# A change to a kernel

A Trainium2 kernel in raw Bass. Each change is traced through the code before it is run; then its result is given, and at the end why.

## The inputs

From the reference program:

~~~python
D_MODEL = 2048
BATCH = 1
SEQ = 256
DEPTH = 2
A_WIDTH = D_MODEL // 2
B_WIDTH = D_MODEL - A_WIDTH
A_GROUPS = 8
A_GROUP_DIM = A_WIDTH // A_GROUPS
CHUNK = 128
CONV_WIDTH = 3
ATTN_HEAD_DIM = 128
ATTN_HEADS = D_MODEL // ATTN_HEAD_DIM
DILATED_BRANCHES = ((128, 1), (512, 4), (2048, 16))
ATTN_BLOCK = 128
ROPE_THETA = 10000.0
FFN_DIM = 4 * D_MODEL
N_EVEN = (DEPTH + 1) // 2
N_ODD = DEPTH // 2
RMS_EPS = 1e-6
LN_EPS = 1e-5
ROPE_DIM = 64
Q_BLOCK = 128
NORM_EPS = 1e-6
NEG_INF = -1e30
DA_HEADS = 4
DA_QK_DIM = 64
DA_V_DIM = 128
DA_WIDTH = DA_HEADS * DA_V_DIM
DA_SUBLN_EPS = 1e-5
SW_HEADS = 16
SW_KV_HEADS = 2
SW_HEAD_DIM = 64
SW_WINDOW = 128
SW_WIDTH = SW_HEADS * SW_HEAD_DIM
SW_KV_WIDTH = SW_KV_HEADS * SW_HEAD_DIM
MLA_HEADS = 4
MLA_NOPE_DIM = 128
MLA_ROPE_DIM = 64
MLA_V_DIM = 128
MLA_Q_RANK = 512
MLA_KV_RANK = 512
MLA_WIDTH = MLA_HEADS * MLA_V_DIM
D_MIX = DA_WIDTH + SW_WIDTH + MLA_WIDTH
D_IN = 5952
_drawn_inputs = setup_inputs
def setup_inputs(seed=0):
    out = dict(first_inputs(seed))
    for name, value in second_inputs(seed + 1).items():
        if name != "x":
            out[name + "_2"] = value
    return out
def setup_inputs(seed=0):
    import zlib
    import numpy as np
    out = dict(_drawn_inputs(seed))
    spreads = {}
    factors = {'pre_norm_w_2': 3.189,
     'post_norm_w_2': 4.845,
     'diff_lambda_q1_2': 3.382,
     'diff_lambda_k1_2': 3.653,
     'diff_lambda_q2_2': 8.0,
     'diff_lambda_k2_2': 4.761,
     'diff_subln_w_2': 8.0,
     'sink_logits_2': 7.836,
     'mla_q_norm_w_2': 8.0,
     'mla_kv_norm_w_2': 8.0}
    for name, (base, spread) in spreads.items():
        noise = np.random.default_rng([zlib.crc32(name.encode()), seed]).standard_normal(out[name].shape)
        drawn = base * np.exp(spread * noise) if base else spread * noise
        out[name] = jnp.asarray(drawn.astype(out[name].dtype))
    for name, factor in factors.items():
        out[name] = (out[name] * factor).astype(out[name].dtype)
    return out
~~~

## The kernel

This version passes the check below. Parts that the changes do not touch are left out, as marked.

~~~python
import math
import numpy as np
import concourse.bass as bass
from concourse import mybir
from contextlib import ExitStack
F32 = mybir.dt.float32
F32R = mybir.dt.float32r
I32 = mybir.dt.int32
ACT = mybir.ActivationFunctionType
ALU = mybir.AluOpType
AXIS_X = mybir.AxisListType.X
P = 128
TOKENS = 256
TB = TOKENS // P
D = 2048
KB = D // P
UNITS = 16
LAYERS = 2
# ... lines 19 to 25 stand in the diff
DA_HEADS, SW_BLOCKS, MLA_HEADS = 4, 8, 4
N_MIX0 = 5 * A_BLOCKS
N_OUT = KB
# ... lines 29 to 39 left out
C_QKV = C_MLP0 + N_MLP
# ... lines 41 to 47 left out
LOADED = CHUNKS + AHEAD
# ... lines 49 to 54 left out
PARTED = 2
PARTED_GROUPS = [(2, 1), (3, 1)] + [(b, 2) for b in range(4, KB, 2)] + [(0, 2)]
LATE = 4
LATENT = 4
# ... lines 59 to 70 left out
N_COLS = LAM_INIT + 2 * LAYERS
# ... lines 72 to 75 left out
def build(nc, stream, x_t, columns, lambdas, w_spatial, b_spatial, positions, tables, out):
    ctx = ExitStack()
    with ctx:
        def sb(name, shape, dt=F32):
            return ctx.enter_context(nc.sbuf_tensor(name, shape, dt))
        sems = {}
        def sem(name):
            if name not in sems:
                sems[name] = ctx.enter_context(nc.semaphore(name))
            return sems[name]
        with nc.sbuf_tensor("raw", [P, 4, UNITS * P], F32) as raw:
# ... lines 87 to 89 left out
        with nc.sbuf_tensor("finished", [P, TB, D], F32) as finished:
            pass
        xs = sb("xs", [P, KB, 2, TOKENS], F32R)
        with nc.sbuf_tensor("x_squares", [P, KB, TOKENS], F32) as x_squares:
# ... lines 94 to 96 left out
        with nc.sbuf_tensor("branch", [P, KB, TOKENS], F32) as branch:
            pass
        with nc.sbuf_tensor("latent", [P, 2 * LATENT, 2, TOKENS], F32R) as latent:
# ... lines 100 to 104 left out
        col = sb("col", [P, N_COLS])
# ... lines 106 to 114 left out
        rope_s = sb("rope_s", [P, 2, TOKENS])
# ... lines 116 to 123 left out
        scale_pre = sb("scale_pre", [P, TOKENS])
# ... lines 125 to 146 left out
        minus_half = sb("minus_half", [P, TB])
        def neg_max(bank, t=None):
            return small[:, 2 * bank:2 * bank + 2] if t is None else small[:, 2 * bank + t:2 * bank + t + 1]
        def denom(bank, t=None):
            return small[:, 4 + 2 * bank:6 + 2 * bank] if t is None else small[:, 4 + 2 * bank + t:5 + 2 * bank + t]
        def inverse(bank, t=None):
# ... lines 153 to 159 left out
        subln_gain, neg_sinks, unused = small[:, 38:40], small[:, 40:72], small[:, 72:74]
        def psum_bank(name):
            return ctx.enter_context(nc.psum_tensor(name, [P, 512], F32))
        acc = [psum_bank(f"acc{i}") for i in range(4)]
        score = [psum_bank(f"score{i}") for i in range(2)]
        head_out = psum_bank("head_out")
        extra = psum_bank("extra")
        final_banks = [(score[0], score[1]), (head_out, acc[0]), (acc[1], acc[2]), (extra, acc[3])]
        landed = [sem(f"landed_{s}") for s in range(4)]
        high_ready, low_ready = sem("high_ready"), sem("low_ready")
        product_done, summed = sem("product_done"), sem("summed")
# ... lines 171 to 178 left out
        def column(i):
            return dyn_col(col, i)
# ... lines 181 to 184 left out
        block = ctx.enter_context(nc.Block())
        @block.sync
        def _(sp):
# ... lines 188 to 199 stand in the diff
            sp.dma_start(gate[:, :].bitcast(I32), positions).then_inc(sem("positions_landed"), 16)
            sp.dma_start(lam_vectors, lambdas).then_inc(sem("lambdas_landed"), 16)
            group = 1
            for m, c in enumerate(SECTIONS):
                with sp.Fori(group, c // 4) as i:
                    for s in range(4):
                        sp.wait_ge(product_done, 4 * i + (s - 3))
                        load(4 * i + s, s)
                for s in range(4):
                    if s == 2:
                        sp.wait_ge(sem("low_passed"), m + 1)
                    else:
                        sp.wait_ge(product_done, c + s - 3)
                    load(c + s, s)
                group = c // 4 + 1
            with sp.Fori(group, LOADED // 4) as i:
                for s in range(4):
                    sp.wait_ge(product_done, 4 * i + (s - 3))
                    load(4 * i + s, s)
            for c in range(LOADED - LOADED % 4, LOADED):
                sp.wait_ge(product_done, c - 3)
                load(c, c % 4)
            for i in range(FINAL_GROUPS):
                g, n = i // TB, i % TB
                sp.wait_ge(sem("token_rows_ready"), i + 1)
                sp.dma_start(out[:, n, g * 4 * P:(g + 1) * 4 * P], finished[:, n, g * 4 * P:(g + 1) * 4 * P])\
                    .then_inc(sem("out_written"), 16)
            sp.wait_ge(sem("out_written"), FINAL_GROUPS * 16)
        @block.tensor
        def _(pe):
            def high_unit(s, kt, x, bank=None):
                nc.tensor.matmul(acc[s if bank is None else bank][:, :], w_high[:, s, kt * P:(kt + 1) * P], x[:, kt, :, :],
                                 start=(kt == first_of[0]), stop=False, skip_group_check=True)
            first_of = [0]
# ... lines 234 to 250 stand in the diff
                pe.wait_ge(*(high or (high_ready, c + 1)))
                for a in units:
                    kt = KT_WIDE * i + a
                    if hooks and a in hooks:
                        hooks[a]()
                    for part in parts:
                        if xs_base is not None:
                            pe.wait_ge(sem("xs_ready" if part else "xs_high"), xs_base + kt + 1)
                        for n in range(TB):
                            mm = nc.tensor.matmul(acc[bank + n][:, :], x[:, kt, part, n * P:(n + 1) * P],
                                                  w_high[:, s, a * WIDE:(a + 1) * WIDE],
                                                  start=(kt == 0 and part == 0), stop=False, skip_group_check=True)
                return mm
            def wide_low(c, i, s, x, bank, units=range(KT_WIDE), low=None):
                pe.wait_ge(*(low or (low_ready, c + 1)))
# ... lines 266 to 272 left out
            def wide_product(c, i, s, x, bank, xs_base=None, hooks=None):
                wide_high(c, i, s, x, bank, xs_base=xs_base, hooks=hooks)
                wide_low(c, i, s, x, bank).then_inc(product_done, 1)
            def product_low_first(c, s, x):
                pe.wait_ge(low_ready, c + 1)
                pe.wait_ge(summed, c - 3)
# ... lines 279 to 285 left out
            def product_last(c, s, x, m):
                whole = acc[s][:, 0:TOKENS]
                pe.wait_ge(high_ready, c + 1)
                pe.wait_ge(summed, c - 3)
# ... lines 290 to 300 left out
            def product_first(c, n):
                pe.wait_ge(high_ready, c + 3)
# ... lines 303 to 309 left out
                pe.wait_ge(sem("xs_ready"), KB * n + 1)
# ... lines 311 to 315 left out
                    pe.wait_ge(sem("xs_ready"), KB * n + kt + 1)
# ... lines 317 to 321 left out
            def product_early(c, split0, late, order=None, hooks=None):
                order = order or list(range(KB))
                early = KB - late
                first_of[0] = order[0]
                for s in range(3):
                    pe.wait_ge(high_ready, c + s + 1)
                    pe.wait_ge(summed, c + s - 3)
# ... lines 329 to 350 left out
            def sum_over_features(part, done):
                column_sums(part, True, True).then_inc(sem(done), 1)
            def spread(r):
                pe.wait_ge(sem("root_ready"), r + 1)
                for n in range(TB):
                    mm = nc.tensor.matmul(extra[:, n * P:(n + 1) * P], root_of[:, n:n + 1].to_broadcast([P, P]), ident,
                                          start=True, stop=True, skip_group_check=True)
                mm.then_inc(sem("spread_done"), 1)
            def stat_pre(n, copied):
                pe.wait_ge(sem("scale_ready"), at(copied))
                pe.wait_ge(sem("square_added"), squares_pre(n) + KB)
                sum_over_features(sum_sq[:, :], "stat_done")
# ... lines 363 to 365 left out
            def stat_post(m, r):
                last_square(m)
                spread(r)
            def parted(c, n, a, k, n_token, bank):
                for part, w in ((0, w_high), (0, w_low), (1, w_high)):
                    mm = nc.tensor.matmul(bank[:, :], xs[:, KB - PARTED + a, part, n_token * P:(n_token + 1) * P],
# ... lines 372 to 394 stand in the diff
                            continue
                        wide_high(c + i, i, i, xs, bank, units=(a,), xs_base=KB * n - PARTED, parts=(0,))
# ... lines 397 to 404 stand in the diff
                for (lo, hi, t0) in ((0, P, 0), (P, COLS, P)):
                    for i, (q, k) in enumerate(pairs):
                        mm = nc.tensor.matmul(score[bank][:, lo:hi], q[:, t0:t0 + P], k[:, 0:hi - lo],
                                              start=(i == 0), stop=(i == len(pairs) - 1))
                mm.then_inc(sem("scores_done"), 1)
            def turn_prob(u, bank, count=1):
                pe.wait_ge(sem("prob_ready"), u + count)
                for lo, to in ((0, 0), (P, P), (2 * P, 2 * P)):
                    mm = nc.tensor.transpose(score[bank][:, to:to + P], prob[:, bank, lo:lo + P], ident)
                mm.then_inc(sem("prob_turned"), count)
            def turn_value(v, o):
                pe.wait_ge(sem("v_scaled"), v + 1)
                pe.wait_ge(sem("out_read"), at(o))
# ... lines 418 to 421 left out
            def weigh(u, bank, values, o, v=None, four=None, part=(0, P), count=1):
                pe.wait_ge(sem("prob_t_ready"), u + count)
                if v is not None:
                    pe.wait_ge(sem("v_ready"), v + 1)
                if four is not None:
                    pe.wait_ge(sem("v_four_ready"), TB * four + TB)
                pe.wait_ge(sem("out_read"), at(o))
# ... lines 429 to 472 left out
            for i, (a, b) in enumerate(FIRST_PIECES):
                last = b == KT_WIDE
                wide_high(0, 0, 0, xs, 0, units=range(a, b), high=None if last else (sem("first_high"), i + 1), xs_base=0)
                mm = wide_low(0, 0, 0, xs, 0, units=range(a, b), low=None if last else (sem("first_low"), i + 1))
# ... lines 477 to 490 left out
            def gating(j, first):
                c = A_BLOCKS + 4 * j
                if first:
                    pe.wait_ge(sem("av_copied"), TB)
# ... lines 495 to 498 left out
                if first:
                    pe.wait_ge(sem("av_copied"), 2 * TB)
# ... lines 501 to 505 left out
            out_section(C_OUT0, 0, 2, 0, order=[b for j in range(A_BLOCKS) for b in (A_BLOCKS + j, j)])
# ... lines 507 to 512 left out
            def dilated_weigh(hd):
                weigh(hd, hd % 2, v_four[:, :, hd % 4 * P:(hd % 4 + 1) * P], hd, four=hd // 4)
            for i in range(HEADS // 4):
# ... lines 516 to 522 stand in the diff
                        wide_product(c + j, j, j, xs, 2 - off)
                        if j == 0:
                            dilated_scores(before)
# ... lines 526 to 528 left out
                        if j == 2:
                            dilated_weigh(before)
                for g in range(4):
# ... lines 532 to 544 stand in the diff
            hd = HEADS - 1
            out_section(C_OUT1, 80, 2, 2, hooks={
                8: lambda: dilated_weigh(hd - 1), 20: lambda: dilated_scores(hd),
# ... lines 548 to 550 left out
            for l in range(LAYERS):
                c0, u0, o0, v0, r0 = C_LAYER2 + N_LAYER2 * l, 16 + 28 * l, 16 + 16 * l, 5 * l - DA_HEADS, 8 + 8 * l
                rot0 = 32 + 22 * l
                def diff_scores(hd):
                    def ready():
                        pe.wait_ge(sem("rotated"), rot0 + 2 * hd + 2)
                    for j in range(2):
                        a = j * (P // 2)
                        scores(u0 + 2 * hd + j, j, [(q_t[a:a + P // 2, :], k_t[a:a + P // 2, :])], ready)
                def diff_stat(hd):
                    pe.wait_ge(sem("head_squared"), DA_HEADS * l + hd + 1)
                    pe.wait_ge(sem("scale_ready"), 5 + 7 * l + hd)
                    sum_over_features(head_sq, "stat_done")
                def diff_turns(hd):
# ... lines 565 to 580 stand in the diff
                            diff_turns(hd - 1)
                        if j == 1 and hd > 1:
                            spread(r0 + hd - 1)
# ... lines 584 to 588 left out
                product(c, 0, xs)
                diff_stat(hd - 1)
                product(c + 1, 1, xs)
# ... lines 592 to 632 left out
                for i in range(N_LATENT):
                    hooks = {1: {14: lambda: window_turns(SW_BLOCKS - 1)}, LATENT + 2: {4: lambda: spread(r0 + 5)}}
# ... lines 635 to 674 left out
                for hd in range(MLA_HEADS):
                    hooks = {15: lambda: mla_scores(hd - 1)} if hd else {
# ... lines 677 to 693 left out
            def rows_of_h(i):
                g, n = i // TB, i % TB
                if i == 0:
                    pe.wait_ge(sem("prob_t_ready"), 16 + 28 * LAYERS)
                    pe.wait_ge(sem("out_read"), 16 + 16 * LAYERS)
                    pe.wait_ge(summed, CHUNKS - 1)
# ... lines 700 to 704 left out
            def rows_of_branch(i):
                g, n = i // TB, i % TB
                pe.wait_ge(sem("gained"), KB * (NORMS - 1) + max(4 * g + 4, KB if i == 3 else 0))
# ... lines 708 to 718 left out
        def _(act):
            def high(c, s, units=UNITS):
                act.wait_ge(landed[s], (c - s) * 4 + 16)
                nc.scalar.activation(w_high[:, s, 0:units * P], raw[:, s, 0:units * P], ACT.Copy)\
                    .then_inc(high_ready, 1)
            def ahead(c, s, units=UNITS):
                high(c + AHEAD, (s + AHEAD) % 4, units)
# ... lines 726 to 730 left out
                nc.scalar.activation(xs[:, b, 0, :], h[:, b, :], ACT.Copy,
                                     scale=column(G_PRE + KB * n + b)).then_inc(sem("xs_high"), 1)
# ... lines 733 to 744 stand in the diff
                        nc.scalar.activation(xs[:, to + b, 0, :], src[:, b, :], ACT.Copy,
                                             scale=column(G_PRE + KB * n + b)).then_inc(sem("part_high"), 1)
            def gain(m, b):
                act.wait_ge(sem("squared"), squares_post(m) + b + 1)
                nc.scalar.activation(dyn(branch, b), dyn(branch, b), ACT.Copy, scale=column(G_POST + KB * m + b))\
                    .then_inc(sem("gained"), 1)
            def out_section(c0, m, more=True, parts=None):
                def one(i, s):
# ... lines 753 to 755 left out
                    square(dyn(branch, 4 * i + s), squares_post(m) + 4 * i + s, s,
                           lambda: act.wait_ge(summed, c + 1))
                    gain(m, 4 * i + s)
                def last(b, s):
# ... lines 760 to 763 left out
                    nc.scalar.activation(branch[:, b, :], acc[s][:, 0:TOKENS], ACT.Copy,
                                         scale=column(G_POST + KB * m + b)).then_inc(sem("gained"), 1)
# ... lines 766 to 815 left out
            def swap(rot, c, s, half, to=swapped, free=None):
                act.wait_ge(summed, c + 1)
                act.wait_ge(sem("rot_sin"), at(rot) if free is None else free)
# ... lines 819 to 824 left out
            def exp_scores(u, bank, sink=None):
                act.wait_ge(sem("negmax_ready"), u + 1)
                for t, (lo, hi) in enumerate(((0, P), (P, COLS))):
                    nc.scalar.activation(prob[:, bank, lo:hi], prob[:, bank, lo:hi], ACT.Exp,
                                         bias=neg_max(bank, t), accum_out=denom(bank, t)).then_inc(sem("exp_ready"), 1)
                if sink is not None:
                    nc.scalar.activation(exp_sink(bank), neg_max(bank), ACT.Exp, bias=sink)\
                        .then_inc(sem("sink_ready"), 1)
            def copy_prob(u, bank, count=1):
                act.wait_ge(sem("prob_turned"), u + count)
                nc.scalar.activation(prob_t[:, bank, :], score[bank][:, 0:COLS], ACT.Copy)\
                    .then_inc(sem("prob_t_ready"), count)
            def copy_value(v, to):
# ... lines 838 to 846 stand in the diff
            for i, (a, b) in enumerate(INPUT_PIECES):
# ... lines 848 to 860 stand in the diff
                k = part * KB // 2
                nc.scalar.activation(x_squares[:, k:k + KB // 2, :], h[:, k:k + KB // 2, :], ACT.Square)\
                    .then_inc(sem("squared"), KB // 2)
            def gelu_av(g):
                act.wait_ge(product_done, 4 * g + 4)
                act.wait_ge(sem("root_ready"), 1)
                for n in range(TB):
                    nc.scalar.activation(a_v[:, n, g * WIDE:(g + 1) * WIDE], acc[2 * g + n][:, :], ACT.Gelu_apprx_tanh,
# ... lines 869 to 905 left out
            def copy_four(i, bank, r, done, free, parts=None):
                act.wait_ge(product_done, done)
# ... lines 908 to 911 left out
                        .then_inc(sem("v_four_ready" if parts is None else "v_four_part"), 1)
            for i in range(HEADS // 4):
                c, off = C_QKV + 12 * i, 2 - 2 * (i % 2)
# ... lines 915 to 929 left out
                for g in range(4):
                    hd, cq, s = 4 * i + g, c + 4 + 2 * g, 2 * g % 4
# ... lines 932 to 949 left out
            for l in range(LAYERS):
                c0, u0, o0, v0 = C_LAYER2 + N_LAYER2 * l, 16 + 28 * l, 16 + 16 * l, 5 * l - DA_HEADS
# ... lines 952 to 1099 left out
        def _(dve):
            V = nc.vector
            def low(c, s, units=UNITS):
                dve.wait_ge(high_ready, c + 1)
                V.tensor_tensor(w_low[:, s, 0:units * P], raw[:, s, 0:units * P], w_high[:, s, 0:units * P],
                                ALU.subtract).then_inc(low_ready, 1)
            def ahead(c, s, units=UNITS):
                low(c + AHEAD, (s + AHEAD) % 4, units)
            def low_half(c, s, part):
                dve.wait_ge(high_ready, c + 1)
# ... lines 1110 to 1113 left out
            def sum_halves(c, s, to=None, bank=None):
                dve.wait_ge(product_done, c + 1)
                V.tensor_reduce(y[:, s % 2, :] if to is None else to,
                                acc[s if bank is None else bank][:, :].rearrange("p (a t) -> p t a", a=2),
                                AXIS_X, ALU.add)\
                    .then_inc(summed, 1)
            def scale_by(to, c, s, scale, done):
                dve.wait_ge(summed, c + 1)
                V.tensor_tensor(to, y[:, s % 2, :], scale, ALU.mult).then_inc(sem(done), 1)
            def mean(r, count, eps, stat_sem, value):
# ... lines 1124 to 1127 left out
            def scale_out(r, copied, to):
                dve.wait_ge(sem("spread_done"), r + 1)
                V.tensor_copy(to, extra[:, 0:TOKENS]).then_inc(sem("scale_ready"), 1)
                dve.wait_ge(sem("scale_ready"), copied + 1)
            def xs_low(n, b, place=None):
                dve.wait_ge(sem("xs_high"), KB * n + (b if place is None else place) + 1)
                V.scalar_tensor_tensor(out=xs[:, b, 1, :], in0=h[:, b, :], scalar=column(G_PRE + KB * n + b),
                                       in1=xs[:, b, 0, :], op0=ALU.mult, op1=ALU.subtract)\
                    .then_inc(sem("xs_ready"), 1)
            def norm(m, n, r, c, k=None, halved=False):
                mean(r, D, NORM_EPS, "square_added", squares_post(m) + KB)
                if halved:
                    low_half(c + 2, 2, 1)
                dve.wait_ge(sem("spread_done"), r + 1)
# ... lines 1142 to 1150 stand in the diff
                        xs_low(n, *late.pop(0))
                    dve.wait_ge(sem("step_ready"), KB * m + done)
                    V.tensor_tensor(h[:, b:b + width, :], h[:, b:b + width, :], stepped, ALU.add)\
                        .then_inc(sem("h_ready"), width)
                    for block in late:
                        xs_low(n, *block)
                    late = [(b + j, done - width + j) for j in range(width)]
                dve.wait_ge(summed, c - 1)
# ... lines 1159 to 1169 stand in the diff
                        dve.wait_ge(sem("part_high"), PARTED * (2 * k + i) + b + 1)
                        V.scalar_tensor_tensor(out=xs[:, to + b, 1, :], in0=src[:, b, :],
                                               scalar=column(G_PRE + KB * n + b), in1=xs[:, to + b, 0, :],
                                               op0=ALU.mult, op1=ALU.subtract).then_inc(sem("part_ready"), 1)
            def add_parts(i, r, k):
                dve.wait_ge(sem("root_ready"), r + 1)
                dve.wait_ge(sem("post_root_kept"), k + 1)
                V.tensor_tensor(both_roots, post_root, root_of, ALU.mult).then_inc(sem("both_roots_ready"), 1)
# ... lines 1178 to 1184 stand in the diff
            def norm_scale(r, sd, copied):
                mean(r, D, NORM_EPS, "stat_done", sd + 1)
                scale_out(r, copied, scale_pre[:, :])
# ... lines 1188 to 1206 left out
            def mlp_section(c0, split0, up0, parts):
                def quarter(q, first, last):
# ... lines 1209 to 1226 left out
                    def one(i, s):
# ... lines 1228 to 1231 left out
                        else:
                            sum_halves(c, s)
                            dve.wait_ge(summed, c + 1)
# ... lines 1235 to 1253 left out
            def rotate_cos(c, s, table):
                dve.wait_ge(summed, c + 1)
# ... lines 1256 to 1276 left out
            def normalise(u, bank, sink=None):
                dve.wait_ge(sem("exp_ready"), 2 * u + 2)
                if sink is not None:
# ... lines 1280 to 1284 left out
                for t, (lo, hi) in enumerate(((0, P), (P, COLS))):
                    op = V.tensor_scalar(prob[:, bank, lo:hi], prob[:, bank, lo:hi], inverse(bank, t), None, ALU.mult)
                op.then_inc(sem("prob_ready"), 1)
            dve.wait_ge(sem("columns_landed"), 16)
# ... lines 1289 to 1302 stand in the diff
                k = part * KB // 2
                dve.wait_ge(sem("squared"), k + KB // 2)
# ... lines 1305 to 1309 left out
            V.tensor_copy(unused, minus_half[:, :]).then_inc(summed, A_BLOCKS)
# ... lines 1311 to 1316 left out
            def gating(j, first):
# ... lines 1318 to 1321 left out
                if first:
                    dve.wait_ge(sem("av_copied"), 2 * TB)
# ... lines 1324 to 1408 left out
            V.tensor_scalar(neg_sinks, col[:, SINK:SINK + 16 * LAYERS], -1.0, None, ALU.mult).then_inc(sem("sinks_ready"), 1)
# ... lines 1410 to 1416 left out
            def scaled_tables(table, to, scale, done, count):
                for i in range(2):
                    op = V.tensor_tensor(to[:, i, :], table[:, i, :], scale, ALU.mult)
                op.then_inc(sem(done), 1)
                dve.wait_ge(sem(done), at(count))
            def no_sums(c):
# ... lines 1423 to 1436 stand in the diff
                dve.wait_ge(sem("inner_ready"), 80 + hd - 1)
                V.tensor_copy(source[:, hd % 2, :], head_out[:, 0:TOKENS]).then_inc(sem("out_read"), 1)
                dve.wait_ge(sem("out_read"), hd + 1)
# ... lines 1440 to 1443 left out
            for i in range(HEADS // 4):
                c, off = C_QKV + 12 * i, 2 - 2 * (i % 2)
# ... lines 1446 to 1456 left out
                for g in range(4):
                    hd, cq, s = 4 * i + g, c + 4 + 2 * g, 2 * g % 4
                    def free():
                        dve.wait_ge(sem("scores_done"), hd)
                    sum_halves(cq, s, bank=(s + off) % 4)
                    rotate_cos(cq, s, rope_s)
                    if g > 0:
                        dilated_max(hd - 1)
# ... lines 1465 to 1476 stand in the diff
            dilated_max(hd)
            normalise(hd, hd % 2)
# ... lines 1479 to 1481 left out
            link(V.tensor_tensor(lam, lam, col[:, LAM_INIT:LAM_INIT + LAYERS], ALU.add))
# ... lines 1483 to 1490 left out
            for l in range(LAYERS):
                c0, u0, o0, v0, r0 = C_LAYER2 + N_LAYER2 * l, 16 + 28 * l, 16 + 16 * l, 5 * l - DA_HEADS, 8 + 8 * l
# ... lines 1493 to 1505 left out
                def diff_finish(hd):
                    scale_out(r0 + 1 + hd, 5 + 7 * l + hd, scale_lat[:, 0, :])
                    V.scalar_tensor_tensor(out=normed[:, :], in0=head_out[:, 0:TOKENS], scalar=dyn_col(subln_gain, l),
                                           in1=scale_lat[:, 0, :], op0=ALU.mult, op1=ALU.mult)\
                        .then_inc(sem("out_read"), 1)
                    dve.wait_ge(sem("out_read"), o0 + hd + 1)
# ... lines 1512 to 1514 left out
                def finish(o, g, done, gate_of=gate[:, :]):
                    dve.wait_ge(sem("head_done"), done)
                    V.tensor_copy(normed[:, :], head_out[:, 0:TOKENS]).then_inc(sem("out_read"), 1)
                    dve.wait_ge(sem("out_read"), o0 + o + 1)
# ... lines 1519 to 1543 left out
                for hd in range(DA_HEADS):
                    c, s, p = c0 + 4 + 3 * hd, 3 * hd % 4, 3 * hd
                    def free():
                        dve.wait_ge(sem("scores_done"), u0 + 2 * hd)
                    sum_halves(c, s, bank=2 if p == 0 else None)
                    rotate_cos(c, s, rope_s)
                    if hd > 1:
                        diff_mean(hd - 2)
                    if hd > 0:
# ... lines 1553 to 1564 stand in the diff
                    sum_halves(c + 2, (s + 2) % 4)
                    gate_in(c + 2, s, hd)
# ... lines 1567 to 1569 left out
                def all_scored():
                    dve.wait_ge(sem("scores_done"), u0)
                sum_halves(c, 0)
                rotate_cos(c, 0, rope_s)
# ... lines 1574 to 1591 left out
                def window(i, first):
                    for g in range(2):
                        b, c = 2 * i + g, c0 + N_DA + N_KV + 4 * i + 2 * g
                        lone = first and g == 0
                        def free():
                            dve.wait_ge(sem("scores_done"), u0 + 8 + 2 * b)
# ... lines 1598 to 1697 left out
def weight_stream(w_in_ab, w_out_ab, w_qkv, w_o, w_up, w_down, w_in_2, w_uq_2, w_ukv_2, w_out_2):
    stream = np.zeros((LOADED, P, UNITS, P), np.float32)
    at = [0]
    def put(columns):
        stream[at[0]] = columns.reshape(UNITS, P, P).transpose(1, 0, 2)
        at[0] += 1
    def blocks(w, first, count=1, width=P):
# ... lines 1705 to 1712 left out
    width = A_BLOCKS * P
# ... lines 1714 to 1726 left out
        for hd in range(4 * i, 4 * i + 4):
# ... lines 1728 to 1732 left out
    for layer in range(LAYERS):
        w = w_in_2[layer]
        wide(w, 1024)
        for hd in range(DA_HEADS):
# ... lines 1737 to 1749 left out
        for hd in range(MLA_HEADS):
# ... lines 1751 to 1755 left out
        order = list(range(512))
# ... lines 1757 to 1762 left out
def per_feature(sink_logits_2, gains_pre, gains_post, conv_w, q_norm, kv_norm, subln):
    col = np.zeros((P, N_COLS), np.float32)
# ... lines 1765 to 1781 left out
def shape_tables():
    t, s = np.arange(TOKENS)[:, None], np.arange(TOKENS)[None, :]
    back = t - s
    count = sum(((back >= 0) & (back % dilation == 0) & (back // dilation <= window // dilation)).astype(int)
# ... lines 1786 to 1823 left out
~~~

## The check

Each version is built for the chip and then run in the instruction-level simulator with its race detector on. The run must end, and the outputs must be finite and agree with the reference within bounds. A version can fail by a data race, a semaphore race, a deadlock, NaN or inf, wrong values, a read of memory that it has not written, or a refusal by the build. The simulator fills memory that was never written with NaN and refuses most reads of bytes that still belong to an earlier tile.

## Change 1, to the kernel above

~~~diff
--- before.py
+++ after.py
@@ -19,7 +19,7 @@
 A_BLOCKS = 8
 WIDE = 4 * P
 KT_WIDE = UNITS // 4
-INPUT_PIECES = [(0, 1), (1, 2), (2, 4), (4, 8), (8, 12), (12, 16)]
+INPUT_PIECES = [(0, 2), (2, 4), (4, 8), (8, 12), (12, 16)]
 FIRST_PIECES = [(0, 1), (1, 2), (2, 4)]
 HEADS = 16
 FFN_QUARTERS = 4
@@ -188,12 +188,15 @@
             def load(c, s):
                 sp.dma_start(raw[:, s, :], stream[c] if isinstance(c, int)
                              else stream[bass.ds(c, 1)].rearrange("a p n -> (a p) n")).then_inc(landed[s], 16)
-            for i, (a, b) in enumerate(FIRST_PIECES):
-                last = b == KT_WIDE
-                sp.dma_start(raw[:, 0, a * WIDE:b * WIDE], stream[0, :, a * WIDE:b * WIDE])\
-                    .then_inc(landed[0] if last else sem(f"first_landed_{i}"), 16)
-            for s in range(1, 4):
-                load(s, s)
+            sp.dma_start(col[:, :], columns).then_inc(sem("columns_landed"), 16)
+            for i, (a, b) in enumerate(INPUT_PIECES):
+                sp.dma_start(h[:, a:b, :], x_t[:, a:b, :]).then_inc(sem(f"x_landed_{i}"), 16)
+                if i > 1:
+                    load(i - 1, i - 1)
+                for p, (a, b) in enumerate(FIRST_PIECES[:2] if i == 0 else FIRST_PIECES[2:] if i == 1 else []):
+                    last = b == KT_WIDE
+                    sp.dma_start(raw[:, 0, a * WIDE:b * WIDE], stream[0, :, a * WIDE:b * WIDE])\
+                        .then_inc(landed[0] if last else sem(f"first_landed_{p}"), 16)
             sp.dma_start(consts[:, :], tables).then_inc(sem("tables_landed"), 16)
             sp.dma_start(spatial, w_spatial).then_inc(sem("spatial_landed"), 16)
             sp.dma_start(bias_s, b_spatial).then_inc(sem("bias_landed"), 16)
@@ -234,17 +237,18 @@
             def low_unit(s, kt, x, stop, start=False, bank=None):
                 return nc.tensor.matmul(acc[s if bank is None else bank][:, TOKENS:], w_low[:, s, kt * P:(kt + 1) * P], x[:, kt, 0, :],
                                         start=start, stop=stop, skip_group_check=True)
-            def product(c, s, x, units=UNITS, hooks=None, bank=None, freed=None):
+            def product(c, s, x, units=UNITS, hooks=None, bank=None, freed=None, order=None):
                 pe.wait_ge(high_ready, c + 1)
                 pe.wait_ge(summed, at(c - 3) if freed is None else freed)
-                first_of[0] = 0
-                for kt in range(units):
+                order = order or list(range(units))
+                first_of[0] = order[0]
+                for kt in order:
                     if hooks and kt in hooks:
                         hooks[kt]()
                     high_unit(s, kt, x, bank)
                 pe.wait_ge(low_ready, c + 1)
-                for kt in range(units):
-                    mm = low_unit(s, kt, x, kt == units - 1, bank=bank)
+                for kt in order:
+                    mm = low_unit(s, kt, x, kt == order[-1], bank=bank)
                 mm.then_inc(product_done, 1)
             def wide_high(c, i, s, x, bank, units=range(KT_WIDE), high=None, xs_base=None, hooks=None,
                           parts=(0, 1)):
@@ -372,23 +376,22 @@
                                           w[:, 0, a * WIDE:(a + 1) * WIDE], start=(a == 0 and part == 0 and w is w_high),
                                           stop=(a == PARTED - 1 and part == 1), skip_group_check=True)
                 return mm
-            def wide_first(c, n, r, bank, k, o, hooks):
+            def wide_first(c, n, r, bank, k, u, hooks=None):
                 m = n - 1
                 pe.wait_ge(summed, c - 2)
                 pe.wait_ge(sem("part_ready"), 2 * PARTED * (k + 1))
-                pe.wait_ge(sem("out_read"), o)
+                pe.wait_ge(sem("prob_t_ready"), u)
                 def block(a):
                     wide_high(c, 0, 0, xs, bank, units=(a,))
                     wide_low(c, 0, 0, xs, bank, units=(a,))
                 block(0)
                 last_square(m)
-                parted(c, n, 0, k, 0, head_out)
+                parted(c, n, 0, k, 0, score[0])
                 block(1)
                 spread(r - 1)
-                parted(c, n, 1, k, 0, head_out)
-                pe.wait_ge(sem("gained"), KB * (m + 1))
-                parted(c, n, 0, k, 1, acc[3])
-                parted(c, n, 1, k, 1, acc[3]).then_inc(sem("parts_done"), 1)
+                parted(c, n, 1, k, 0, score[0])
+                parted(c, n, 0, k, 1, score[1])
+                parted(c, n, 1, k, 1, score[1]).then_inc(sem("parts_done"), 1)
                 for i in range(3):
                     for a in range(KT_WIDE):
                         if i == 0 and a < PARTED:
@@ -397,8 +400,14 @@
                         wide_low(c + i, i, i, xs, bank, units=(a,))
                         mm = wide_high(c + i, i, i, xs, bank, units=(a,), xs_base=KB * n - PARTED, parts=(1,))
                     mm.then_inc(product_done, 1)
-                wide_product(c + 3, 3, 3, xs, bank, xs_base=KB * n - PARTED, hooks=hooks)
-                pe.wait_ge(sem("xs_ready"), KB * (n + 1))
+                wide_product(c + 3, 3, 3, xs, bank, xs_base=KB * n - PARTED)
+            def first_query(c, n, r, copied, bank):
+                def updated():
+                    stat_pre(n, copied)
+                    pe.wait_ge(sem("xs_ready"), KB * (n + 1))
+                product(c, 0, xs, bank=bank, order=list(range(PARTED, KB)) + list(range(PARTED)),
+                        hooks={0: updated})
+                spread(r)
             def scores(u, bank, pairs, q_ready):
                 q_ready()
                 pe.wait_ge(sem("prob_t_ready"), at(u - 1))
@@ -516,7 +525,7 @@
                 c, off = C_QKV + 12 * i, 2 - 2 * (i % 2)
                 before = 4 * i - 1
                 if i == 0:
-                    wide_first(c, 2, 4, 2 - off, 0, 0, hooks={0: lambda: stat_pre(2, 2)})
+                    wide_first(c, 2, 4, 2 - off, 0, 0)
                 else:
                     pe.wait_ge(summed, c - 2)
                     for j in range(4):
@@ -532,13 +541,14 @@
                     hd, cq, s = 4 * i + g, c + 4 + 2 * g, 2 * g % 4
                     if g == 1:
                         pe.wait_ge(sem("v_four_ready"), TB * i + TB)
-                    product(cq, s, xs, bank=(s + off) % 4, hooks={2: lambda: spread(4)} if hd == 0 else None)
+                    if hd == 0:
+                        first_query(cq, 2, 4, 2, off)
+                    else:
+                        product(cq, s, xs, bank=(s + off) % 4)
                     if g > 0:
                         dilated_scores(hd - 1)
                     if g > 1:
                         dilated_weigh(hd - 2)
-                    if hd == 0:
-                        pe.wait_ge(sem("v_four_ready"), TB)
                     product(cq + 1, s + 1, xs, bank=(s + 1 + off) % 4)
                     if g > 0:
                         turn_prob(hd - 1, (hd - 1) % 2)
@@ -565,16 +575,17 @@
                     turn_prob(u0 + 2 * hd, 0, count=2)
                 def diff_weigh(hd):
                     weigh(u0 + 2 * hd, 0, v_four[:, :, hd * P:(hd + 1) * P], o0 + hd, four=HEADS // 4 + l, count=2)
-                wide_first(c0, 4 + l, r0, 0, 1 + l, o0, hooks={0: lambda: stat_pre(4 + l, 4 + 7 * l)})
+                wide_first(c0, 4 + l, r0, 0, 1 + l, u0)
                 for hd in range(DA_HEADS):
                     for j in range(3):
                         p = 3 * hd + j
                         c = c0 + 4 + p
-                        if p == 1:
+                        if p == 4:
                             pe.wait_ge(sem("v_four_ready"), TB * (HEADS // 4 + l + 1))
-                        product(c, p % 4, xs, bank=(p + 2) % 4 if p < 2 else p % 4,
-                                freed=c - 1 if p in (2, 3) else None,
-                                hooks={2: lambda: spread(r0)} if p == 0 else None)
+                        if p == 0:
+                            first_query(c, 4 + l, r0, 4 + 7 * l, 2)
+                        else:
+                            product(c, p % 4, xs, bank=3 if p == 1 else p % 4, freed=c - 1 if p in (2, 3) else None)
                         if j == 0 and hd > 1:
                             diff_stat(hd - 2)
                         if j == 1 and hd > 0:
@@ -733,12 +744,15 @@
             def norm_input(n, c, k=None):
                 order = list(range(KB)) if k is None else list(range(PARTED, KB)) + list(range(PARTED))
                 for i, b in enumerate(order):
+                    if k is not None and b == 0:
+                        high(c + 3, 3)
                     act.wait_ge(sem("h_ready"), KB * (n - 1) + i + 1)
                     if k is not None and b == KB - PARTED:
                         act.wait_ge(sem("parts_done"), k + 1)
                     input_high(n, b)
                     square(h[:, b, :], squares_pre(n) + i, i, lambda: None)
-                high(c + 3, 3)
+                if k is None:
+                    high(c + 3, 3)
             def parts_high(n):
                 for to, src in ((0, h), (KB - PARTED, branch)):
                     for b in range(PARTED):
@@ -838,9 +852,6 @@
                 act.wait_ge(sem("v_turned"), v + 1)
                 nc.scalar.activation(to[:, :, :], head_out[:, TOKENS:].rearrange("p (n f) -> p n f", n=TB), ACT.Copy)\
                     .then_inc(sem("v_ready"), 1)
-            nc.scalar.dma_start(col[:, :], columns).then_inc(sem("columns_landed"), 16)
-            for i, (a, b) in enumerate(INPUT_PIECES):
-                nc.scalar.dma_start(h[:, a:b, :], x_t[:, a:b, :]).then_inc(sem(f"x_landed_{i}"), 16)
             act.wait_ge(sem("half_set"), 1)
             nc.scalar.activation(sq[:, 0, 0:TB], minus_half[:, :], ACT.Copy)
             act.wait_ge(sem("columns_landed"), 16)
@@ -848,13 +859,13 @@
                 act.wait_ge(sem(f"x_landed_{i}"), 16)
                 for kt in range(a, b):
                     input_high(0, kt)
-                if i < len(FIRST_PIECES):
+                for p, (a, b) in enumerate(FIRST_PIECES[:2] if i == 0 else FIRST_PIECES[2:] if i == 1 else []):
                     last = b == KT_WIDE
-                    act.wait_ge(landed[0] if last else sem(f"first_landed_{i}"), 16)
+                    act.wait_ge(landed[0] if last else sem(f"first_landed_{p}"), 16)
                     nc.scalar.activation(w_high[:, 0, a * WIDE:b * WIDE], raw[:, 0, a * WIDE:b * WIDE], ACT.Copy)\
                         .then_inc(high_ready if last else sem("first_high"), 1)
-                else:
-                    high(i - 2, i - 2)
+                if i > 1:
+                    high(i - 1, i - 1)
             ahead(1, 1)
             ahead(2, 2)
             for part in range(2):
@@ -1142,9 +1153,15 @@
                 late, done = [], 0
                 for i, (b, width) in enumerate(NORM_GROUPS if k is None else PARTED_GROUPS):
                     scale = extra[:, 0:TOKENS].unsqueeze(1).to_broadcast([P, width, TOKENS])
-                    stepped = score[i % 2][:, 0:width * TOKENS].rearrange("p (a t) -> p a t", a=width)
+                    place = score[i % 2] if k is None else acc[3 - i % 2]
+                    stepped = place[:, 0:width * TOKENS].rearrange("p (a t) -> p a t", a=width)
+                    if k is not None and b == 0:
+                        for block in late:
+                            xs_low(n, *block)
+                        late = []
+                        low(c + 3, 3)
                     done += width
-                    dve.wait_ge(sem("gained"), KB * m + b + width)
+                    dve.wait_ge(sem("gained"), KB * m + b + width if k is None else KB * (m + 1))
                     V.tensor_tensor(stepped, branch[:, b:b + width, :], scale, ALU.mult)\
                         .then_inc(sem("step_ready"), width)
                     if late:
@@ -1159,11 +1176,12 @@
                 if k is None:
                     V.tensor_copy(unused, acc[3][:, 0:TB]).then_inc(summed, 1)
                 else:
+                    V.tensor_copy(unused, minus_half[:, :]).then_inc(summed, 5)
                     V.tensor_copy(post_root, root_of).then_inc(sem("post_root_kept"), 1)
-                    V.tensor_copy(unused, minus_half[:, :]).then_inc(summed, 1)
                 for block in late:
                     xs_low(n, *block)
-                low(c + 3, 3)
+                if k is None:
+                    low(c + 3, 3)
             def parts_low(n, k):
                 for i, (to, src) in enumerate(((0, h), (KB - PARTED, branch))):
                     for b in range(PARTED):
@@ -1178,7 +1196,7 @@
                 dve.wait_ge(sem("both_roots_ready"), k + 1)
                 dve.wait_ge(sem("parts_done"), k + 1)
                 dve.wait_ge(sem("v_four_part"), TB * k + TB)
-                for n, bank in enumerate((head_out, acc[3])):
+                for n, bank in enumerate(score):
                     V.scalar_tensor_tensor(out=v_four[:, n, :], in0=bank[:, :], scalar=both_roots[:, n:n + 1],
                                            in1=v_four[:, n, :], op0=ALU.mult, op1=ALU.add)\
                         .then_inc(sem("v_four_ready"), 1)
@@ -1289,14 +1307,14 @@
             for i, (a, b) in enumerate(INPUT_PIECES):
                 for kt in range(a, b):
                     xs_low(0, kt)
-                if i < len(FIRST_PIECES):
+                for p, (a, b) in enumerate(FIRST_PIECES[:2] if i == 0 else FIRST_PIECES[2:] if i == 1 else []):
                     last = b == KT_WIDE
-                    dve.wait_ge(*((high_ready, 1) if last else (sem("first_high"), i + 1)))
+                    dve.wait_ge(*((high_ready, 1) if last else (sem("first_high"), p + 1)))
                     V.tensor_tensor(w_low[:, 0, a * WIDE:b * WIDE], raw[:, 0, a * WIDE:b * WIDE],
                                     w_high[:, 0, a * WIDE:b * WIDE], ALU.subtract)\
                         .then_inc(low_ready if last else sem("first_low"), 1)
-                else:
-                    low(i - 2, i - 2)
+                if i > 1:
+                    low(i - 1, i - 1)
             ahead(1, 1)
             ahead(2, 2)
             for part, to in enumerate((sum_sq, turned)):
@@ -1423,14 +1441,13 @@
                 dve.wait_ge(summed, c)
                 V.tensor_copy(unused, minus_half[:, :]).then_inc(summed, 4)
             def four_chunks(c, r, sd, copied, tables, done, count, i, k):
-                no_sums(c)
                 ahead(c + 1, 1)
                 mean(r, D, NORM_EPS, "stat_done", sd + 1)
                 ahead(c + 2, 2)
+                scale_out(r, copied, scale_pre[:, :])
+                scaled_tables(tables, rope_s, scale_pre[:, :], done, count)
                 add_parts(i, r, k)
                 ahead(c + 3, 3)
-                scale_out(r, copied, scale_pre[:, :])
-                scaled_tables(tables, rope_s, scale_pre[:, :], done, count)
             four_chunks(C_QKV, 4, 2, 2, rope1, "rope1_scaled", 1, 0, 0)
             def head_low_out(hd):
                 dve.wait_ge(sem("inner_high"), 80 + hd + 1)
@@ -1465,12 +1482,15 @@
                     rotate(2 * hd, 2 * hd, rope_s, q_t, free)
                     if g > 0:
                         normalise(hd - 1, (hd - 1) % 2)
-                    ahead(cq, s)
+                    if hd:
+                        ahead(cq, s)
                     sum_halves(cq + 1, s + 1, bank=(s + 1 + off) % 4)
                     rotate_cos(cq + 1, s + 1, rope_s)
                     if g > 1:
                         head_low_out(hd - 2)
                     rotate(2 * hd + 1, 2 * hd + 1, rope_s, k_t, free)
+                    if hd == 0:
+                        ahead(cq, s)
                     ahead(cq + 1, s + 1)
             hd = HEADS - 1
             head_low_out(hd - 1)
@@ -1553,12 +1573,15 @@
                         diff_gate_out(hd - 1)
                         combine(hd - 1)
                     rotate(rot0 + 2 * hd, cos0 + 2 * hd, rope_s, q_t, free)
-                    ahead(c, s)
+                    if hd:
+                        ahead(c, s)
                     sum_halves(c + 1, (s + 1) % 4, bank=3 if p == 0 else None)
                     rotate_cos(c + 1, s + 1, rope_s)
                     if hd > 1:
                         diff_finish(hd - 2)
                     rotate(rot0 + 2 * hd + 1, cos0 + 2 * hd + 1, rope_s, k_t, free)
+                    if hd == 0:
+                        ahead(c, s)
                     ahead(c + 1, (s + 1) % 4)
                     if hd > 1:
                         split_low(split0 + hd - 2, hd - 2, 0)
~~~

### Trace

1. Hunks in order.
- INPUT_PIECES goes from six pieces to five.
- SP now issues col, h, and chunk 0 in three parts, interleaved with chunks 1 to 3.
- `product` gains `order`.
- `wide_first` moves `parted` from head_out/acc[3] to score[0]/score[1]. Its out_read and gained waits go, and a prob_t_ready wait comes.
- New `first_query` holds stat_pre, the full xs wait and spread.
- Callers change; one v_four_ready wait goes and another moves from p==1 to p==4.
- ACT `norm_input` does high(c+3,3) before block 0.
- ACT loses its input DMAs, and its startup loop is regrouped.
- DVE `norm` steps in acc[3]/acc[2], does low(c+3) earlier and adds 5 to summed.
- `add_parts` reads score.
- The DVE startup loop is regrouped.
- `four_chunks` is reordered, without no_sums.
- `ahead(cq,s)` is delayed for head 0 in both attention loops.

2. Startup. SP at i=0 loads h blocks 0-1, then FIRST_PIECES[:2] on first_landed_0 and first_landed_1. At i=1 it loads h 2-3, then piece (2,4), where `last` is true, on landed[0]. At i=2,3,4 it does load(1), load(2), load(3). ACT raises first_high to 1 and 2, then high_ready to 1, then runs high(1..3). DVE waits first_high 1 and 2 through `p + 1`, then high_ready 1. The rebinding of a, b happens after `range(a, b)` is built. PE waits first_high 1, 2 and first_low 1, 2 as before. landed[0] gets one 16 for chunk 0, so chunk 4 still waits for 32. Col readers on ACT and DVE keep columns_landed. Startup is consistent.

3. `product` with order 2..15,0,1. `first_of[0] = 2` makes the first high unit start the whole bank; the low units accumulate and the last has kt == 1. The default order equals range(units), so other callers are unchanged.

4. Does first_query read xs blocks before they are final? The wide product of c+3 waits up to KB*n-2+16 = KB*n+14 on xs_ready. DVE emits blocks 2..15 at places 0..13, so exactly those are ready. Before kt=0 the hook waits KB*(n+1). Blocks 0 and 1 are covered.

5. Are score[0]/score[1] free for `parted`? PE waits `prob_t_ready` at u: 0, 16 or 44. A layer has 8+16+4 = 28 units, and rows_of_h uses the same 16 + 28*LAYERS sum. Earlier DVE stepping in score by unparted norms lies before part_ready, whose increments come from later DVE instructions that themselves wait on ACT's part_high. The Trainium skill gives ACT and DVE as strict FIFO. The banks are free.

6. Can scores overwrite them before add_parts reads? Dilated: dilated_scores(0) follows the g==1 wait on v_four_ready. Layers: the wait is now at p==4, and the diff_scores call is in omitted lines, perhaps at p=2. diff_scores waits rotated rot0+2 through `ready`. The rotate calls stand on DVE after four_chunks, so after add_parts in the same FIFO. An early call is therefore also held.

7. The p==4 wait against acc[0]/acc[1], which copy_four reads: p=0,1,2,3 use banks 2,3,2,3, and bank 0 is first reused at p=4. For dilated i=0, bank (2+2)%4=0 is first used at g=1, after its wait. The deleted hd==0 wait protected acc[3], which no longer holds a part. p=2 waits summed c0+5, after the sum of p=0.

8. DVE stepping in acc[3]/acc[2]. Every parted group waits `gained` at KB*(m+1), so the reads of the last output bank are finished, and the PE writes feeding them are complete. Of the acc banks, wide_first writes only acc[0] and acc[1] meanwhile. There are nine groups: i=7 (blocks 14,15) uses acc[2], i=8 (blocks 0,1) acc[3]. first_query writes acc[2] after waiting summed (c+4)-3 = c+1. DVE brings summed from c-1 to c+4 only after group 8's add was issued, and FIFO completes that first. acc[3] is written next with a wait of c+2, after the hook's xs_ready wait too. No PSUM bank overlap is found.

9. summed total. Before: c-1, +1, +4 = c+4. Now: c-1, +5 = c+4. sum of c+4 gives c+5 as before. PE's c-2 wait at wide_first is met earlier. The visible swaps wait for c+5 or more. post_root is copied after this increment, but root_of is rewritten only after the later mean on DVE, and both_roots still waits post_root_kept.

10. Deadlock around low(c+3). DVE after group 7 flushes xs_low for 14 and 15, needing xs_high KB*n+14. ACT's input_high(14) needs h_ready from group 7 (given) and parts_done. PE reaches parts_done needing low_ready c+1, part_ready and root_ready r, with no xs of the new norm. ACT then runs high(c+3): SP's load needs product_done c, already reached. DVE low(c+3) proceeds and group 8 follows. ACT then waits h_ready for blocks 0,1, which group 8 supplies. No cycle.

11. Deadlock in four_chunks. Low(c+4) needs high(c+4), whose load needs product_done c+1. PE then passes stat_pre, since all squares depend on h_ready already given, and raises stat_done. root_ready follows from the DVE mean. low(c+5) needs product_done c+2, reached. PE finishes chunk c+4 with low_ready c+5 and spreads; scale_out continues. add_parts waits v_four_part, which ACT makes after product_done for the wide chunks. low(c+6) needs product_done c+3. PE's v_four_ready wait is then met. The exact ACT interleave is omitted, but no printed dependency points back.

12. Delayed ahead. Dilated: low(c+7) now follows the k rotation. That rotation needs chunk c+5, whose low half was made in four_chunks; chunk c+6 also has its low. Low order remains c+7, c+8. Layers are the same with c0. PE's scores(0) waits for the two rotations and comes right after chunk c+6.

13. extra: stat_pre waits for all KB squares, hence all h updates that read it; spread(r) follows root_ready. scale_ready counts 2 and 4+7l are unchanged. The sum's exact columns are omitted, but its ordering is at least as late as before.

14. Values. Parts still get both_roots times the branch product, and chunk 0 units 0,1 are skipped later as before. xs[14..15] is overwritten only after parts_done.

15. The riskiest access is PE writing acc[2]/acc[3] after DVE's stepping, closed by the +5 on summed and by xs_ready. The second is score reuse before p==4, closed by the rotated wait. The forecast is a pass, with remaining doubt in the omitted ACT order.

Verdict before the run: it passes the check (chance of passing: 80 in 100).

### Result

The version passed the check.

## Why change 1 passed

A near version deadlocked:

~~~text
DeadlockException: Deadlock detected!
simulate(): machine quiescent with 13 timeline(s) still parked — deadlock:
  Core 0: ACT waits for DVE, DVE waits for ACT.
  The program has branches, so an instruction said to be still to come may never run.
  Core 0: ACT is stuck at I-13454 (Activation, kernel.py:742): h_ready (Sem168) is 30 and must be >= 31. DVE I-17847 (TensorTensor, kernel.py:1167) would add 2, but comes 4 instructions after I-17843, where DVE is stuck; 27 more instructions would add to it.
  Core 0: DVE is stuck at I-17843 (TensorTensor, kernel.py:1112): high_ready (Sem104) is 187 and must be >= 188. ACT I-13462 (Activation, kernel.py:733) 
~~~

From that version to this one:

~~~diff
--- before.py
+++ after.py
@@ -745,4 +745,6 @@
                 order = list(range(KB)) if k is None else list(range(PARTED, KB)) + list(range(PARTED))
                 for i, b in enumerate(order):
+                    if k is not None and b == 0:
+                        high(c + 3, 3)
                     act.wait_ge(sem("h_ready"), KB * (n - 1) + i + 1)
                     if k is not None and b == KB - PARTED:
@@ -750,5 +752,6 @@
                     input_high(n, b)
                     square(h[:, b, :], squares_pre(n) + i, i, lambda: None)
-                high(c + 3, 3)
+                if k is None:
+                    high(c + 3, 3)
             def parts_high(n):
                 for to, src in ((0, h), (KB - PARTED, branch)):
~~~

The easiest place to break is the end of the parted norm. DVE now runs `low(c + 3, 3)` at `b == 0`, before the last group's add. That `low` waits `high_ready` at c+4.

In the near version ACT ran `high(c + 3, 3)` only after its loop. At block 0 (i = 14) it first waited `h_ready` at 16·1 + 14 + 1 = 31. The message shows exactly this for n = 2: `h_ready` is 30 and must be 31, while I-17847, which adds 2, comes 4 instructions after DVE's stuck I-17843. DVE there needs `high_ready` 188 and has 187. Each engine held what the other needed.

Here `if k is not None and b == 0: high(c + 3, 3)` stands before that `h_ready` wait. Its load needs only `product_done` c. DVE then passes `low`, the last group adds 2, and ACT gets blocks 0 and 1. The rule comes from the code and the message: on two in-order queues, a producer must not sit behind a wait that its consumer's queue meets only later.

The moved stepping in acc[2] and acc[3] is safe as well. `summed` gets its +5 only after group 8, and the next writes of those banks wait for c+1 and c+2.

On a chip. No chip run of this version is shown, and a pass in the simulator leaves that open.

The trace in hindsight. The forecast was right. Step 10 decided it: it walks DVE's early `low(c+3)` against ACT's `high(c+3)` and the `h_ready` wait for blocks 0 and 1, the very cycle of the near run. Steps 8 and 9 recount correctly: nine groups, acc[2] then acc[3], and c-1 plus 5 gives c+4. Step 6 rested on the left-out `diff_scores` call, and step 11 left ACT's interleave open; the pass settles both for the simulator. Step 13 left the column sums unseen.

To carry over. When one engine's half of a high/low pair moves ahead of a wait or add in its queue, check where the other engine's half stands relative to the semaphore that this add raises, on the last trip of the loop.
